# A change to a kernel

A Trainium2 kernel in Tile. Each change is traced through the code before it is run; then its result is given, and at the end why.

## The inputs

From the reference program:

~~~python
D_MODEL = 1024
BATCH = 1
SEQ = 512
DEPTH = 1
DEC_BATCH = 8
DEC_SEQ = 1
PAST_LEN = 4096
PAGE_SIZE = 128
RET_HEADS = 4
RET_DK = 128
RET_DV = 128
GDN_HEADS = 4
GDN_DK = 128
GDN_DV = 128
CONV_W = 4
D_FF = 2816
CHUNK = 64
ROPE_BASE = 10000.0
EPS = 1e-6
RET_QK = RET_HEADS * RET_DK
RET_V = RET_HEADS * RET_DV
GDN_QK = GDN_HEADS * GDN_DK
GDN_V = GDN_HEADS * GDN_DV
CONV_DIM = 2 * GDN_QK + GDN_V
SPLITS = (RET_QK, RET_QK, RET_V, RET_V, CONV_DIM, GDN_V, GDN_HEADS, GDN_HEADS, D_MODEL, D_MODEL)
D_IN = sum(SPLITS)
kernel_name = "hybrid_retention_gdn_macaron_step"
_drawn_inputs = setup_inputs
def setup_inputs(seed: int = 0) -> dict:
    key = jax.random.key(seed)
    ks = iter(jax.random.split(key, 40))
    f32 = jnp.float32
    L = DEPTH
    def nrm(shape, scale):
        return scale * jax.random.normal(next(ks), shape, f32)
    def gain(n):
        return 1.0 + nrm((L, n), 0.02)
    return {
        "x_prompt": nrm((BATCH, SEQ, D_MODEL), 1.0),
        "x_sample": nrm((DEC_BATCH, DEC_SEQ, D_MODEL), 1.0),
        "state_ret": nrm((L, DEC_BATCH, RET_HEADS, RET_DK, RET_DV), 0.1),
        "state_gdn": nrm((L, DEC_BATCH, GDN_HEADS, GDN_DK, GDN_DV), 0.1),
        "state_conv": nrm((L, DEC_BATCH, CONV_W - 1, CONV_DIM), 1.0),
        "ffn1_pre_g": gain(D_MODEL),
        "ffn1_post_g": gain(D_MODEL),
        "ffn1_w_gate": nrm((L, D_MODEL, D_FF), D_MODEL ** -0.5),
        "ffn1_w_up": nrm((L, D_MODEL, D_FF), D_MODEL ** -0.5),
        "ffn1_w_down": nrm((L, D_FF, D_MODEL), D_FF ** -0.5),
        "mix_pre_g": gain(D_MODEL),
        "mix_post_g": gain(D_MODEL),
        "w_in": nrm((L, D_MODEL, D_IN), D_MODEL ** -0.5),
        "ret_norm_g": gain(RET_V),
        "gdn_conv_w": nrm((L, CONV_W, CONV_DIM), CONV_W ** -0.5),
        "gdn_a_log": jnp.log(jax.random.uniform(next(ks), (L, GDN_HEADS), f32, 1.0, 16.0)),
        "gdn_dt_bias": nrm((L, GDN_HEADS), 0.5),
        "gdn_norm_g": gain(GDN_DV),
        "w_ret_branch": nrm((L, RET_V, D_MODEL), RET_V ** -0.5),
        "w_gdn_branch": nrm((L, GDN_V, D_MODEL), GDN_V ** -0.5),
        "w_out": nrm((L, D_MODEL, D_MODEL), D_MODEL ** -0.5),
        "ffn2_pre_g": gain(D_MODEL),
        "ffn2_post_g": gain(D_MODEL),
        "ffn2_w_gate": nrm((L, D_MODEL, D_FF), D_MODEL ** -0.5),
        "ffn2_w_up": nrm((L, D_MODEL, D_FF), D_MODEL ** -0.5),
        "ffn2_w_down": nrm((L, D_FF, D_MODEL), D_FF ** -0.5),
    }
def setup_inputs(seed=0):
    import zlib
    import numpy as np
    out = dict(_drawn_inputs(seed))
    spreads = {}
    factors = {'ffn1_post_g': 3.809,
     'mix_post_g': 10.763,
     'ret_norm_g': 19.582,
     'gdn_norm_g': 25.565,
     'ffn2_pre_g': 17.769,
     'ffn2_post_g': 34.286}
    for name, (base, spread) in spreads.items():
        noise = np.random.default_rng([zlib.crc32(name.encode()), seed]).standard_normal(out[name].shape)
        drawn = base * np.exp(spread * noise) if base else spread * noise
        out[name] = __import__('jax').numpy.asarray(drawn.astype(out[name].dtype))
    for name, factor in factors.items():
        out[name] = (out[name] * factor).astype(out[name].dtype)
    return out
~~~

## The kernel

This version passes the check below. Parts that the changes do not touch are left out, as marked.

~~~python
import numpy as np
import concourse.bass as bass
import concourse.tile as tile
from concourse import mybir
from contextlib import ExitStack
F32 = mybir.dt.float32
F32R = mybir.dt.float32r
AF = mybir.ActivationFunctionType
ALU = mybir.AluOpType
AX = mybir.AxisListType
PSUM = bass.MemoryType.PSUM
DRAM = bass.MemoryType.DRAM
P = 128
D = 1024
KD = D // P
SEQ = 512
DEC = 8
TOK = SEQ + DEC
FF = 2816
KF = FF // P
H = 4
NCH = SEQ // P
CONV_W = 4
PAST = 4096
EPS = 1e-6
DK_SCALE = 128 ** -0.5
HC = TOK // 2
HALVES = ((0, HC), (HC, HC))
PIECES, PW = 4, HC // 4
KH = KD // 2
PAD = CONV_W - 1
TURN = 48
WARM = 9
RAW_BUFS, SPLIT_BUFS, AHEAD = 2, 9, 2
SUM_LAG = 6
SLOTS = 68
PLAIN = {1: 2, 2: 3}
SPLIT_H = 10
V_G1PRE, V_G1POST, V_MPRE, V_MPOST, V_G2PRE, V_G2POST = 0, 8, 16, 24, 32, 40
V_RNORM, V_GNORM, V_CONV, V_ALOG, V_DT = 48, 52, 53, 101, 105
V_COLS = 109
RQ, RK, RV, RG, CQ, CK, CV, GZ, GR, GG, GAB = range(11)
def proj_order():
    order = [(GAB, 0)]
    for group in ((CK, CQ, CV), (RQ, RK, RV), (RG,), (GZ,)):
        order += [(kind, h) for h in range(H) for kind in group]
    for kind in (GR, GG):
        order += [(kind, m) for m in range(KD)]
    return order
# ... lines 50 to 65 left out
SEVEN = ((0, "B11", 0), (2, "T3", 1), (0, "T2", 3), (2, "T4", 4), (1, "B21", 5), (0, "T1", 6), (0, "B22", 9))
def stream(first):
    at = []
    for m in range(first, KF):
        for i, (_, _, place) in enumerate(SEVEN):
            if m == KF - 1 and i == 4:
                place = 6.5
            at.append((7 * m + place, m, i))
    return [(m, i) for _, m, i in sorted(at)]
class Kernel:
    def __init__(self, ctx, tc, a):
        self.tc, self.nc, self.a = tc, tc.nc, a
        nc = tc.nc
        pool = lambda name, **kw: ctx.enter_context(tc.tile_pool(name=name, **kw))
        self.cpool = pool("const", bufs=1)
        self.big = pool("big", bufs=SLOTS)
        self.raw = pool("raw", bufs=RAW_BUFS)
        self.whl = pool("whl", bufs=SPLIT_BUFS)
        self.wk = pool("wk", bufs=2)
        self.sm = pool("small", bufs=8)
        self.ps = pool("ps", bufs=8, space=PSUM)
        self.dram = pool("scratch", bufs=1, space=DRAM)
        self.n = 0
        self.unit_list = units()
        self.group, g, pairs = [], -1, {}
        for u in self.unit_list:
            if u[0] != "seven":
                g += 1
                self.group.append(g)
                continue
            if u[1:3] not in pairs:
                g += 1
                pairs[u[1:3]] = g
            self.group.append(pairs[u[1:3]])
        self.group.append(g + 1)
        self.first_of = {}
        for j, g in enumerate(self.group):
            self.first_of.setdefault(g, j)
        kinds = [u[0] for u in self.unit_list]
        self.on_pool = {kinds.index("win") + n for n in (3, 4)} | {kinds.index("gu2") + 3}
        self.urgent = {kinds.index("win") + 2, kinds.index("gu2") + 2}
        self.loaded = {}
        self.split_done = {}
        self.raw_next = self.split_next = self.use_next = 0
        self.slots_used = 0
        self.freed = []
        self.sums_due = []
        self.hold_sums = True
        self.rooted = False
        self.ahead = 0
        self.tasks = []
        self.share_split = False
        self.hold = False
        self.now = 0
    def spawn(self, gen):
        self.tasks.append([self.now, gen])
    def tick(self):
        self.now += 1
        self.add_sums()
        self.prefetch()
        for t in list(self.tasks):
            if t[0] <= self.now:
                try:
                    t[0] = self.now + (next(t[1]) or 1)
                except StopIteration:
                    self.tasks.remove(t)
    def finish(self):
        while self.tasks:
            self.tick()
    def name(self, s):
        self.n += 1
        return f"{s}_{self.n}"
    def slot(self, name, shape=(P, TOK), dt=F32):
        return self.big.tile(list(shape), dt, tag="b", name=self.name(name))
    def work(self, tag, n):
        bufs = {"t": 2, "s": 2, "u": 3, "v": 1, "q": 2, "c": 1}.get(tag, 1)
        return self.wk.tile([P, n], F32, tag=tag, name=self.name(tag), bufs=bufs)
    def small(self, name, shape):
        return self.sm.tile(list(shape), F32, tag="s", name=self.name(name))
    def const(self, name, shape):
        return self.cpool.tile(list(shape), F32, name=self.name(name))
    def bank(self, name):
        return self.ps.tile([P, 512], F32, tag="p", name=self.name(name))
    def dbank(self, name, n):
        return self.bank(name)[:, 0:n]
    def load_to(self, j):
        nc, a = self.nc, self.a
        while self.raw_next < min(self.group[min(j, len(self.unit_list))] + RAW_BUFS, self.group[-1]):
            u = self.unit_list[self.first_of[self.raw_next]]
            if u[0] == "seven":
                w, m = a[f"gu{u[1]}"], u[2]
                t = self.raw.tile([P, KD, P], F32, tag="raw", name=self.name("raw"))
                s1, s3, a22 = (self.slot(x, (P, KH, P)) for x in ("s1", "s3", "a22"))
                nc.sync.dma_start(out=t, in_=w[2 * m])
                nc.sync.dma_start(out=s1, in_=w[2 * m + 1, :, 0:KH])
                nc.sync.dma_start(out=s3, in_=w[2 * m, :, 0:KH])
                nc.sync.dma_start(out=a22, in_=w[2 * m + 1, :, KH:KD])
                self.sums_due.append((self.now + SUM_LAG, self.raw_next, s1, w[2 * m + 1, :, KH:KD]))
                self.sums_due.append((self.now + SUM_LAG, self.raw_next, s3, w[2 * m + 1, :, 0:KH]))
                t = [t[:, 0:KH], s3, None, a22, t[:, KH:KD], s1, None]
            else:
                kind, m, k0, k1 = u
                t = self.raw.tile([P, k1 - k0, P], F32, tag="raw", name=self.name("raw"))
                nc.sync.dma_start(out=t, in_=a[kind][m, :, k0:k1, :])
            self.loaded[self.raw_next] = t
            self.raw_next += 1
    def add_sums(self, upto=-1):
        while self.sums_due and (self.sums_due[0][0] <= self.now and not self.hold_sums or self.sums_due[0][1] <= upto):
            _, _, out, term = self.sums_due.pop(0)
            self.nc.gpsimd.dma_start(out=out, in_=term, accum_op=ALU.add)
    def cost(self, j):
        return 1 if self.unit_list[j][0] == "seven" else 2
    def prefetch(self, force=False, most=9):
        if self.hold and not force:
            return
        free = SPLIT_BUFS + sum(1 for t in self.freed if force or t + 2 <= self.now)
        last = self.split_next + most
        while self.split_next < min(last, len(self.unit_list)):
            j = self.split_next
            seven = self.cost(j) == 1
            if j >= self.use_next + (8 if seven and self.ahead else self.ahead) or self.slots_used + self.cost(j) > free:
                break
            if seven:
                self.split_seven(j)
            else:
                nk = self.unit_list[j][3] - self.unit_list[j][2]
                self.split(j, [slice(z, z + 2) for z in range(0, nk, 2)] if j in self.urgent else [slice(0, nk)])
            self.load_to(self.split_next)
    def started(self, j):
        self.split_next += 1
        self.slots_used += self.cost(j)
    def split(self, j, parts):
        if j not in self.split_done:
            self.load_to(j)
            nk = self.unit_list[j][3] - self.unit_list[j][2]
            self.split_done[j] = tuple(self.whl.tile([P, nk, P], F32R, tag="w", name=self.name("w" + t)) for t in ("hi", "lo"))
            self.started(j)
        t = self.loaded[self.group[j]]
        hi, lo = self.split_done[j]
        eng = self.nc.gpsimd if j in self.on_pool or self.share_split and j % 2 else self.nc.vector
        for ks in parts:
            self.nc.scalar.copy(hi[:, ks], t[:, ks])
            eng.tensor_tensor(lo[:, ks], t[:, ks], hi[:, ks].bitcast(F32), ALU.subtract)
    def split_seven(self, j):
        nc = self.nc
        self.load_to(j)
        i = self.unit_list[j][3]
        t = self.loaded[self.group[j]]
        if i:
            self.add_sums(self.group[j])
        s2, s4 = 2, 6
        if i == s2:
            t[s2] = self.slot("s2", (P, KH, P))
            nc.vector.scalar_tensor_tensor(out=t[s2], in0=t[5], scalar=-1.0, in1=t[0], op0=ALU.mult, op1=ALU.subtract)
        w = self.whl.tile([P, 2, KH, P], F32R, tag="w", name=self.name("w7"))
        self.split_done[j] = (w[:, 0], w[:, 1])
        self.started(j)
        nc.scalar.copy(w[:, 0], t[i])
        nc.vector.tensor_tensor(w[:, 1], t[i], w[:, 0].bitcast(F32), ALU.subtract)
        if i == 4:
            t[s4] = self.slot("s4", (P, KH, P))
            nc.vector.tensor_tensor(t[s4], t[4], t[s2], ALU.subtract)
    def next_unit(self):
        i = self.use_next
        self.use_next += 1
        self.prefetch()
        if i not in self.split_done:
            self.prefetch(True)
        return self.split_done.pop(i)
    def release(self, n=2):
        self.freed += [self.now] * n
    def passes(self, w, k, xhl, ps, first, last, more=False):
        hi, lo = w
        xh, xl = xhl
        mm = self.nc.tensor.matmul
        mm(ps, hi[:, k, :], xh, start=first, stop=False, skip_group_check=more)
        mm(ps, hi[:, k, :], xl, start=False, stop=False, skip_group_check=more)
        mm(ps, lo[:, k, :], xh, start=False, stop=last, skip_group_check=more)
    def product(self, ws, xs, name, release=1):
        ps = [self.dbank(name, n) for _, n in HALVES]
        steps = [(w, i, k) for w, ks in ws for i, k in enumerate(ks)]
        last = len(steps) - 1
        for s, (w, i, k) in enumerate(steps):
            for hf in range(2):
                while len(xs[hf]) <= k:
                    self.tick()
                self.passes(w, i, xs[hf][k], ps[hf], s == 0, s == last)
            if s == last or steps[s + 1][0] is not w:
                self.release(2 * release)
            self.tick()
        return ps
    def staged(self, jobs, size, xs, name, done, by_k):
        count = 0
        steps = [None] * len(jobs)
        for hf in range(2):
            n = HALVES[hf][1]
            ps = [None] * len(jobs)
            order = [(j, s) for j in range(len(jobs)) for s in range(size)]
            if by_k:
                order = [(j, s) for s in range(size) for j in range(len(jobs))]
            for j, s in order:
                if steps[j] is None:
                    steps[j] = [(w, i, k) for w, ks in jobs[j]() for i, k in enumerate(ks)]
                w, i, k = steps[j][s]
                while len(xs[hf]) <= k:
                    self.tick()
                if ps[j] is None:
                    ps[j] = self.dbank(name, n)
                last = s == size - 1
                self.passes(w, i, xs[hf][k], ps[j], s == 0, last)
                if hf and (last or steps[j][s + 1][0] is not w):
                    self.release()
                count += 1
                if count % 2 == 0:
                    self.tick()
                if last:
                    done(j, hf, ps[j])
    def root(self, ps, n, scale, plus=None):
        m = self.small("ms", [P, n])
        if plus is None:
            self.nc.vector.tensor_scalar(m[0:PW], ps[0:PW, 0:n], scale, EPS, ALU.mult, ALU.add)
        else:
            self.nc.vector.scalar_tensor_tensor(out=m[0:PW], in0=ps[0:PW, 0:n], scalar=scale, in1=plus, op0=ALU.mult, op1=ALU.add)
        r = self.small("rs", [P, n])
        self.nc.gpsimd.tensor_tensor(r[0:PW], m[0:PW], self.mhalf[0:PW].to_broadcast([PW, n]), ALU.pow)
        return m, r
    def sums(self, ps, acc, n):
        for c in range(n):
            self.nc.tensor.matmul(ps[0:PW, c : c + 1], acc[:, c * PW : (c + 1) * PW], self.ones[:, 0:1], start=True, stop=True)
    def spread(self, r):
        pb = self.bank("rb")
        for c in range(PIECES):
            self.nc.tensor.matmul(
                pb[:, c * PW : (c + 1) * PW], r[0:PW, c : c + 1].to_broadcast([PW, P]), self.ident[0:PW, 0:PW], start=True, stop=True
            )
        return pb[:, 0:HC]
    def rstd(self, acc, scale, wait, plus):
        ps = self.bank("ss")
        self.sums(ps, acc, PIECES)
        _, r = self.root(ps, PIECES, scale, plus)
        yield wait
        return self.spread(r)
    def split_x(self, k, hf, gcol):
        nc = self.nc
        c0, n = HALVES[hf]
        x = self.x[k][:, c0 : c0 + n]
        g = self.vec[:, gcol + k : gcol + k + 1]
        t = self.slot("xhl", (P, 2, n), F32R)
        hi, lo = t[:, 0], t[:, 1]
        nc.scalar.activation(hi, x, AF.Copy, scale=g)
        nc.vector.scalar_tensor_tensor(out=lo, in0=x, scalar=g, in1=hi.bitcast(F32), op0=ALU.mult, op1=ALU.subtract)
        return hi, lo
    def square_sum(self, acc, src, hf, first, eng):
        nc = self.nc
        n = HALVES[hf][1]
        if first:
            nc.scalar.activation(acc, src, AF.Square)
        else:
            sq = self.work("s", n)
            nc.scalar.activation(sq, src, AF.Square)
            eng.tensor_tensor(acc, acc, sq, ALU.add)
    def square(self, k, hf, eng):
        c0, n = HALVES[hf]
        x, out = self.x[k][:, c0 : c0 + n], self.sq[k][:, c0 : c0 + n]
        if eng is self.nc.scalar:
            eng.activation(out, x, AF.Square)
        else:
            eng.tensor_tensor(out, x, x, ALU.mult)
    def pre_rms(self, xs, r, plus):
        nc = self.nc
        self.sq = sq = [self.slot("sq") for _ in range(KD)]
        for hf, (c0, n) in enumerate(HALVES):
            cs = slice(c0, c0 + n)
            for k in range(KD):
                while len(xs[hf]) <= k:
                    yield 1
                self.square(k, hf, nc.scalar)
            if hf:
                self.prefetch(True, 1)
            for k in range(1, KD):
                nc.vector.tensor_tensor(sq[0][:, cs], sq[0][:, cs], sq[k][:, cs], ALU.add)
        yield 2
        yield from self.inverse_rms(sq[0], r, plus)
        self.hold = False
    def inverse_rms(self, acc, r, plus):
        nc = self.nc
        ps = self.bank("ss")
        self.sums(ps, acc, 2 * PIECES)
        m, s = self.root(ps, 2 * PIECES, 1.0 / D)
        if plus is not None:
            nc.vector.tensor_scalar(plus[0:PW], m[0:PW], EPS, None, ALU.mult)
        self.rooted = True
        yield 2
        out = self.wk.tile([P, TOK], F32, tag="rb", name=self.name("rb"), bufs=1)
        for hf, (c0, n) in enumerate(HALVES):
            pb = self.spread(s[:, hf * PIECES : (hf + 1) * PIECES])
            if hf:
                nc.vector.tensor_copy(out[:, c0 : c0 + n], pb)
            else:
                nc.scalar.copy(out[:, c0 : c0 + n], pb)
        for hf, (c0, n) in enumerate(HALVES):
            r[hf] = out[:, c0 : c0 + n]
        self.hold_sums = False
    def post(self, y, acc, hf, gnext, xs, r, plus, plus_next):
        nc = self.nc
        c0, n = HALVES[hf]
        cs = slice(c0, c0 + n)
        self.hold = self.hold_sums = gnext is not None
        yield 1
        r2 = yield from self.rstd(acc, 1.0 / D, 2 if gnext is None else 3, plus and plus[0:PW, hf * PIECES : (hf + 1) * PIECES])
        if gnext is None:
            r2s = self.work("u", n)
            nc.scalar.copy(r2s, r2)
            ts = []
            for i in range(KD + 1):
                if i < KD:
                    alone = i in (1, 4)
                    ts.append(self.slot("t", (P, n)))
                    (nc.gpsimd if alone else nc.vector).tensor_tensor(ts[i], y[i][:, cs], r2s if alone else r2, ALU.mult)
                if i:
                    k = i - 1
                    xk = self.x[k][:, cs]
                    (nc.gpsimd if k in (1, 4, 6) else nc.vector).tensor_tensor(xk, xk, ts[k], ALU.add)
                    nc.sync.dma_start(out=self.a["yT"][:, k, cs], in_=xk)
                yield 1
            return
        if not hf:
            self.rooted = False
            self.spawn(self.pre_rms(xs, r, plus_next))
        lag = 2
        for k in range(KD + lag):
            if k < KD:
                t = self.work("t", n)
                nc.vector.tensor_tensor(t, y[k][:, cs], r2, ALU.mult)
                xk = self.x[k][:, cs]
                nc.gpsimd.tensor_tensor(xk, xk, t, ALU.add)
            if k >= lag:
                xs[hf].append(self.split_x(k - lag, hf, gnext))
            yield 1
    def down(self, xin, pieces, gpost, gnext, held, plus=None, plus_next=None, x_from=None):
        nc = self.nc
        y = []
        acc = [self.work(f"acc{hf}", HC) for hf in range(2)]
        xs, r = [[], []], [None, None]
        def evac(d, hf, ps):
            if len(y) <= d:
                y.append(self.slot("y"))
            c0, n = HALVES[hf]
            self.square_sum(acc[hf], ps, hf, d == 0, nc.vector)
            nc.vector.tensor_scalar(y[d][:, c0 : c0 + n], ps, gpost[:, d : d + 1], None, ALU.mult)
            if d == KD - 1:
                self.spawn(self.post(y, acc[hf], hf, gnext, xs, r, plus, plus_next))
        def job():
            ws, k = [], 0
            for cnt in pieces:
                ws.append((self.next_unit(), range(k, k + cnt)))
                k += cnt
            return ws
        for d in range(KD - held):
            if d == 2 and x_from is not None:
                self.x = [self.slot("x") for _ in range(KD)]
                for k in range(KD):
                    nc.sync.dma_start(out=self.x[k], in_=x_from[:, k, :])
            ps = self.product(job(), xin, "dn")
            for hf in range(2):
                evac(d, hf, ps[hf])
        self.staged([job] * held, sum(pieces), xin, "dn", lambda j, hf, ps: evac(KD - held + j, hf, ps), False)
        return xs, r
    def two_first(self, xs, name, by_k):
        banks = [[None, None], [None, None]]
        early = self.slot("early")
        def done(j, hf, ps):
            if j == 0:
                c0, n = HALVES[hf]
                self.nc.scalar.copy(early[:, c0 : c0 + n], ps)
                ps = early[:, c0 : c0 + n]
            banks[j][hf] = ps
        self.staged([lambda: [(self.next_unit(), range(KD))]] * 2, KD, xs, name, done, by_k)
        return banks
    def token_factors(self, xs, gcol, F):
        nc = self.nc
        while len(xs[1]) < KD or not self.rooted:
            yield 1
        tt, stt = nc.vector.tensor_tensor, nc.vector.scalar_tensor_tensor
        for k in range(KH):
            x1, x2 = self.x[k], self.x[k + KH]
            x11, x12, x21, x22 = x1[:, 0:HC], x1[:, HC:TOK], x2[:, 0:HC], x2[:, HC:TOK]
            g1, g2 = (self.vec[:, gcol + z : gcol + z + 1] for z in (k, k + KH))
            ta, tb = self.slot("ta", (P, 2, HC)), self.slot("tb", (P, 2, HC))
            d = self.slot("xd", (P, 2, HC))
            nc.scalar.activation(d[:, 0], x22, AF.Copy, scale=g2)
            tt(d[:, 1], x11, x12, ALU.subtract)
            stt(out=ta[:, 1], in0=x12, scalar=g1, in1=d[:, 0], op0=ALU.mult, op1=ALU.subtract)
            nc.scalar.activation(ta[:, 0], d[:, 1], AF.Copy, scale=g1)
            stt(out=tb[:, 0], in0=x11, scalar=g1, in1=ta[:, 1], op0=ALU.mult, op1=ALU.subtract)
            stt(out=tb[:, 1], in0=x21, scalar=g2, in1=tb[:, 0], op0=ALU.mult, op1=ALU.subtract)
            yield 1
            for t, names in ((ta, ("T1", "T3")), (tb, ("T2", "T4"))):
                hi, lo = self.slot("th", (P, 2, HC), F32R), self.slot("tl", (P, 2, HC), F32R)
                nc.scalar.copy(hi, t)
                tt(lo, t, hi.bitcast(F32), ALU.subtract)
                for z in range(2):
                    F[names[z]].append((hi[:, z], lo[:, z]))
            F["B11"].append(xs[0][k])
            F["B21"].append(xs[0][k + KH])
            F["B22"].append(xs[1][k + KH])
            yield 2
    def seven(self, F, name, banks, i):
        b, tokens, _ = SEVEN[i]
        w = self.next_unit()
# ... lines 476 to 485 left out
    def ffn(self, plain, xs, r, gpre, gpost, gnext, plus, plus_next, x_from):
# ... lines 487 to 490 left out
        F = {x: [] for x in ("B11", "B21", "B22", "T1", "T2", "T3", "T4")}
        def split_h(h):
            hh = self.slot("hh", (P, TOK), F32R)
            hl = self.slot("hl", (P, TOK), F32R)
            nc.scalar.copy(hh, h)
            yield 1
            tt(hl, h, hh.bitcast(F32), ALU.subtract)
            for hf, (c0, n) in enumerate(HALVES):
                hx[hf].append((hh[:, c0 : c0 + n], hl[:, c0 : c0 + n]))
        def hidden(pg, pu):
            h = self.slot("h")
            while r[0] is None or r[1] is None:
                yield 1
            ts = [self.work("t", HC) for _ in range(2)]
            for hf in range(2):
                tt(ts[hf], pg[hf], r[hf], ALU.mult)
            yield 1
            ss = [self.work("s", HC) for _ in range(2)]
            for hf in range(2):
                nc.scalar.activation(ss[hf], ts[hf], AF.Silu)
            yield 1
            for hf, (c0, n) in enumerate(HALVES):
                tt(h[:, c0 : c0 + n], pu[hf], ss[hf], ALU.mult)
            yield 2
            yield from split_h(h)
        def pair(m):
# ... lines 517 to 545 left out
            def first(t):
                yield 1
                s = self.work("s", HC)
                nc.scalar.activation(s, t, AF.Silu)
                yield 1
                tt(h[:, 0:HC], v["c21"], s, ALU.mult)
            def second(t):
                yield 1
                s = self.work("s", HC)
                nc.scalar.activation(s, t, AF.Silu)
                yield 1
                tt(h[:, HC:TOK], v["c22"], s, ALU.mult)
                if m < SPLIT_H:
                    yield 1
                    yield from split_h(h)
                else:
                    hs.append(h)
            return banks, at
        self.spawn(self.token_factors(xs, gpre, F))
        self.spawn(hidden(*self.two_first(xs, "g", True)))
        for m in range(1, plain):
            pg = self.product([(self.next_unit(), range(KD))], xs, "g")
            pu = self.product([(self.next_unit(), range(KD))], xs, "u")
            self.spawn(hidden(pg, pu))
        while r[0] is None or r[1] is None:
            self.tick()
        pairs = {}
        for m, i in stream(plain):
            if m not in pairs:
                pairs[m] = pair(m)
            banks, at = pairs[m]
            self.seven(F, "sv", banks, i)
            at(i)
        def late():
            while len(hx[1]) < SPLIT_H or len(hs) < KF - SPLIT_H:
                yield 1
            for h in hs:
                yield from split_h(h)
                yield 1
        self.spawn(late())
        return self.down(hx, (8, 7, 7), gpost, gnext, 1, plus, plus_next, x_from)
    def run(self):
        nc, a = self.nc, self.a
        c = self.cpool
        warm = c.tile([P, 1], F32, name="warm")
        nc.gpsimd.memset(warm, 0.0)
        nc.scalar.activation(warm, warm, AF.Silu)
        self.vec = c.tile([P, V_COLS], F32, name="vec")
        nc.sync.dma_start(out=self.vec, in_=a["vec"])
        self.x = [self.slot("x") for _ in range(KD)]
        self.ones = c.tile([P, P], F32, name="ones")
        nc.gpsimd.memset(self.ones, 1.0)
        self.mhalf = c.tile([P, 1], F32, name="mhalf")
        nc.gpsimd.memset(self.mhalf, -0.5)
        ps = self.bank("warm")
# ... lines 601 to 605 left out
        self.cst = c.tile([P, 3, P], F32, name="cst")
        nc.sync.dma_start(out=self.cst, in_=a["cst"])
        self.ident, self.triu, self.negm = (self.cst[:, i, :] for i in range(3))
        self.gh = c.tile([P, 16], F32, name="gh")
# ... lines 610 to 612 left out
        xs, r = [[], []], [None, None]
# ... lines 614 to 618 left out
        self.split(2, [slice(0, KD)])
        self.sq = [self.slot("sq") for _ in range(KD)]
        for hf, (sq_eng, add_eng) in enumerate(((nc.gpsimd, nc.gpsimd), (nc.scalar, nc.vector))):
            c0, n = HALVES[hf]
            acc = self.sq[0][:, c0 : c0 + n]
            for k in range(KD):
                self.square(k, hf, sq_eng)
                if k:
                    add_eng.tensor_tensor(acc, acc, self.sq[k][:, c0 : c0 + n], ALU.add)
        self.ahead = AHEAD
        def begin():
            yield 12
            yield from self.inverse_rms(self.sq[0], r, plus1)
        self.spawn(begin())
        xs, r = self.ffn(PLAIN[1], xs, r, V_G1PRE, self.gh[:, 0:8], V_MPRE, plus1, None, a["xT"])
        xs, r = self.mixer(xs, r, plus2)
        x2 = self.dram.tile([P, KD, TOK], F32, name="x2")
        def keep():
            while len(xs[1]) < KD or r[1] is None:
                yield 1
            for k in range(KD):
                nc.sync.dma_start(out=x2[:, k, :], in_=self.x[k])
                yield 1
# ... lines 642 to 644 left out
    def load_first(self):
        nc, a = self.nc, self.a
        t = self.raw.tile([P, KD, P], F32, tag="raw", name=self.name("raw"))
        self.loaded[0] = t
        self.raw_next = 1
        for k in range(0, KD, 2):
            ks = slice(k, k + 2)
            nc.sync.dma_start(out=t[:, ks], in_=a["gu1"][0, :, ks, :])
            for z in (k, k + 1):
                nc.sync.dma_start(out=self.x[z][:, 0:HC], in_=a["xT"][:, z, 0:HC])
        self.load_to(0)
    def evac_r(self, out, ps, r, off=0):
        for hf, (c0, n) in enumerate(HALVES):
            self.nc.vector.tensor_tensor(out[:, off + c0 : off + c0 + n], ps[hf], r[hf], ALU.mult)
    def mixer(self, xs, r, plus_next):
# ... lines 660 to 662 left out
        self.kcol = c.tile([P, H], F32, name="kcol")
        nc.sync.dma_start(out=self.kcol, in_=a["ret_col"])
        def positions():
            self.cos = sl("cos", (P, TOK))
            self.sin = sl("sin", (P, TOK))
            nc.sync.dma_start(out=self.cos, in_=a["rope"][:, 0, :])
            nc.sync.dma_start(out=self.sin, in_=a["rope"][:, 1, :])
            self.dT = sl("dT", (P, H, P))
            nc.sync.dma_start(out=self.dT, in_=a["ret_d"])
            self.grow = sl("grow", (P, H, P))
            nc.sync.dma_start(out=self.grow, in_=a["ret_row"])
            yield 8
            for hf, (c0, n) in enumerate(HALVES):
                for t in (self.cos, self.sin):
                    nc.gpsimd.tensor_tensor(t[:, c0 : c0 + n], t[:, c0 : c0 + n], r[hf], ALU.mult)
# ... lines 678 to 681 left out
        self.cprm = c.tile([P, 12, PAD], F32, name="cprm")
        self.rdec = c.tile([P, 3, H, DEC], F32, name="rdec")
        self.go, self.ro = [None] * H, [None] * H
        self.ohl, self.oparts, self.sgd = {}, {}, {}
        self.on_dec_r = c.tile([P, H, DEC], F32, name="on_dec_r")
        self.on_dec_g = c.tile([P, H, DEC], F32, name="on_dec_g")
        self.turn = 0
        self.gcol = None
        self.dec_done = set()
        tiles, gate, lead = {}, {}, {}
        def project(kind, h):
            if kind == GAB:
                lead[GAB, 0], lead[CK, 0] = self.two_first(xs, "p", True)
                return
            if (kind, h) == (CK, 0):
                return
            ps = self.product([(self.next_unit(), range(KD))], xs, "p")
            if lead:
                lead[kind, h] = ps
                if len(lead) < 4:
                    return
                while r[0] is None or r[1] is None:
                    self.tick()
                self.spawn(self.gates(self.gate_rows(lead[GAB, 0])))
                for kind in (CK, CQ):
                    tiles[kind] = self.conv(lead[kind, 0], kind, 0)
                lead.clear()
                self.share_split = True
                kind = CV
            if (kind, h) == (CK, 1):
                self.spawn(positions())
            if kind in (CQ, CK, CV):
                tiles[kind] = self.conv(ps, kind, h)
                if kind == CV:
                    self.spawn(self.gdn_head(h, tiles[CQ], tiles[CK], tiles[CV]))
                    if h == H - 1:
                        self.spawn(self.decode_gdn())
            elif kind in (RQ, RK):
                tiles[kind] = self.rope(ps, kind, h)
            elif kind == RV:
                v = sl("rv", (P, TOK))
                self.evac_r(v, ps, r)
                nc.gpsimd.tensor_copy(self.rdec[:, 2, h, :], v[:, SEQ:TOK])
                self.spawn(self.ret_head(h, tiles[RQ], tiles[RK], v))
                if h == H - 1:
                    self.spawn(self.decode_ret())
            elif kind in (RG, GZ):
                s = sl("sg", (P, TOK))
                self.evac_r(s, ps, r)
                self.spawn(self.finish_head(kind, h, s))
            else:
                t = sl("gate", (P, TOK))
                self.evac_r(t, ps, r)
                gate[kind, h] = t
                def tanh():
                    yield 2
                    nc.scalar.activation(t, t, AF.Tanh, scale=0.5)
                self.spawn(tanh())
        for kind, h in proj_order()[: -2 * KD]:
            project(kind, h)
        yx, part = [[], []], []
        for out, g in ((RG, GR), (GZ, GG)):
            for m in range(0, KD, 2):
                project(g, m)
                project(g, m + 1)
                if m == 0:
                    while any((out, h) not in self.oparts for h in range(H)) or out not in self.dec_done:
                        self.tick()
                    self.finish_decode(out)
                    ox = [[self.ohl[out, h, hf] for h in range(H)] for hf in range(2)]
# ... lines 752 to 756 left out
        self.share_split = False
        return self.down(yx, (8,), self.vec[:, V_MPOST : V_MPOST + 8], V_G2PRE, 3, None, plus_next)
    def branch(self, g, m, gate, ps, part, yx):
        nc = self.nc
        yield 1
# ... lines 762 to 772 left out
        for hf, (c0, n) in enumerate(HALVES):
# ... lines 774 to 778 left out
        for hf, (c0, n) in enumerate(HALVES):
# ... lines 780 to 786 left out
    def tr(self, out, in_):
        p = in_.shape[0]
        self.nc.tensor.transpose(out, in_, self.ident[0:p, 0:p])
    def gate_rows(self, ps):
        rows = self.slot("rows", (P, TOK))
        for hf, (c0, n) in enumerate(HALVES):
            self.nc.vector.tensor_tensor(rows[0:8, c0 : c0 + n], ps[hf][0:8], self.r[hf][0:8], ALU.mult)
        return rows
    def gates(self, rows):
# ... lines 796 to 801 left out
        ga = c.tile([P, 5, H], F32, name="ga")
        gb = c.tile([P, 5, H], F32, name="gb")
# ... lines 804 to 826 left out
        g = c.tile([P, 5, H], F32, name="gg")
# ... lines 828 to 831 left out
        beta = c.tile([P, 5, H], F32, name="beta")
# ... lines 833 to 846 left out
        self.gcol = c.tile([P, NCH, H], F32, name="gcol")
        nc.vector.tensor_copy(self.gcol, pc[:, 0:16])
        self.dgb = c.tile([P, 2, H, DEC], F32, name="dgb")
        nc.scalar.activation(self.dgb[:, 0], pc[:, 16:48], AF.Exp)
        nc.vector.tensor_copy(self.dgb[:, 1], pc[:, 48:80])
        self.neg_eg = c.tile([P, NCH, H], F32, name="neg_eg")
        nc.scalar.activation(self.neg_eg, self.gcol, AF.Exp)
        nc.vector.tensor_scalar(self.neg_eg, self.neg_eg, -1.0, None, ALU.mult)
        self.ekd = c.tile([P, NCH, H], F32, name="ekd")
    def decays(self, h):
# ... lines 857 to 878 left out
        return eg, dt
    def conv(self, ps, kind, h):
        nc = self.nc
        i = {CQ: 0, CK: 4, CV: 8}[kind] + h
        cin = self.slot("cin", (P, PAD + SEQ))
        nc.vector.memset(cin[:, 0:PAD], 0.0)
        for hf, (c0, n) in enumerate(HALVES):
            n = min(n, SEQ - c0)
            nc.vector.tensor_tensor(cin[:, PAD + c0 : PAD + c0 + n], ps[hf][:, 0:n], self.r[hf][:, 0:n], ALU.mult)
        new = slice(SEQ - HC, HC)
        nc.vector.tensor_tensor(self.cdec[:, i, PAD, :], ps[1][:, new], self.r[1][:, new], ALU.mult)
        nc.gpsimd.tensor_copy(self.cprm[:, i, :], cin[:, SEQ : SEQ + PAD])
        acc = self.slot("cv", (P, SEQ))
        w = self.vec[:, V_CONV + 4 * i : V_CONV + 4 * i + 4]
        nc.scalar.activation(acc, cin[:, 0:SEQ], AF.Copy, scale=w[:, 0:1])
        for j in range(1, CONV_W):
            nc.vector.scalar_tensor_tensor(
                out=acc, in0=cin[:, j : j + SEQ], scalar=w[:, j : j + 1], in1=acc, op0=ALU.mult, op1=ALU.add
            )
        self.spawn(self.silu_later(acc))
        return acc
    def silu_later(self, t):
        yield 5
        self.nc.scalar.activation(t, t, AF.Silu)
    def rope(self, ps, kind, h):
        nc = self.nc
        out = self.slot("rp", (P, TOK))
        for hf, (c0, n) in enumerate(HALVES):
            t = self.work("u", n)
            o = out[:, c0 : c0 + n]
            nc.vector.tensor_tensor(o, ps[hf], self.cos[:, c0 : c0 + n], ALU.mult)
            nc.vector.tensor_tensor(t[0:64], ps[hf][64:128], self.sin[0:64, c0 : c0 + n], ALU.mult)
            nc.vector.tensor_tensor(t[64:128], ps[hf][0:64], self.sin[64:128, c0 : c0 + n], ALU.mult)
            nc.vector.tensor_tensor(o, o, t, ALU.add)
        nc.gpsimd.tensor_copy(self.rdec[:, 0 if kind == RQ else 1, h, :], out[:, SEQ:TOK])
        return out
    def bc(self, col):
        return col.unsqueeze(2).to_broadcast([P, NCH, P])
    def transposed(self, src):
        pt = self.bank("tr")
        for i in range(NCH):
            self.tr(pt[:, i * P : (i + 1) * P], src[:, i * P : (i + 1) * P])
        return pt
# ... lines 922 to 973 left out
    def gdn_head(self, h, q, k, v):
# ... lines 975 to 990 left out
        cols = self.const("cols", [P, 6, NCH])
# ... lines 992 to 1008 left out
        AT = sl("AT", (P, NCH, P))
# ... lines 1010 to 1033 left out
        TT = out[0]
# ... lines 1035 to 1041 left out
        U = AT
        S = sl("S", (P, NCH, P))
# ... lines 1044 to 1084 left out
    def inverse(self, AT, out, eng):
        nc, a = self.nc, self.a
        sl = self.slot
        NB = P // 32
        s1 = self.dram.tile([NB, NCH, 32, 32], F32, tag="s1", name=self.name("s1"), bufs=2)
# ... lines 1090 to 1093 left out
        L = [sl("L", (P, 16, 32)) for _ in range(2)]
# ... lines 1095 to 1112 left out
        s2 = self.dram.tile([NB, NCH, 32, 32], F32, tag="s2", name=self.name("s2"), bufs=2)
# ... lines 1114 to 1117 left out
        TT = sl("TT", (P, NCH, P))
# ... lines 1119 to 1162 left out
    def finish_head(self, kind, h, sg):
# ... lines 1164 to 1166 left out
        sgd = self.cpool.tile([P, DEC], F32, name=self.name("sgd"))
# ... lines 1168 to 1183 left out
        for hf, (c0, n) in enumerate(HALVES):
            self.ohl[kind, h, hf] = (hi[:, c0 : c0 + n], lo[:, c0 : c0 + n])
    def column_sums(self, src, n):
        ps = self.bank("cs")
        self.nc.tensor.matmul(ps[:, 0:n], self.ones, src, start=True, stop=True)
        return ps[:, 0:n]
    def rsqrt(self, src, n, scale, name, out):
        nc = self.nc
        ps = self.bank("cs")
# ... lines 1193 to 1202 left out
    def broadcast_rows(self, cols, name):
        nc = self.nc
        pt = self.bank("tr32")
        self.tr(pt[0:32, 0:P], cols)
        rows = self.slot(name, (32, P))
        nc.vector.tensor_copy(rows, pt[0:32, 0:P])
        d = self.dram.tile([32 * P], F32, name=self.name(name))
        nc.sync.dma_start(out=d.rearrange("(r e) -> r e", e=P), in_=rows)
        return d
    def state_update(self, rows, k, src, decay, out):
        nc = self.nc
        for i in range(8):
# ... lines 1215 to 1217 left out
                out=rb.rearrange("p b e -> p (b e)"), in_=rows[i * 512 : (i + 1) * 512].unsqueeze(0).to_broadcast([P, 512])
            )
            s = self.load_state(src, i)
            yield 13
            decay(s, h, b0)
            yield 4
            for b in range(4):
# ... lines 1225 to 1228 left out
    def load_state(self, src, i):
        h, b0 = i // 2, 4 * (i % 2)
        s = self.slot("sd", (P, 4, P))
        self.nc.sync.dma_start(out=s, in_=src[:, h, b0 : b0 + 4, :])
        return s
    def state_products(self, src, rhs, n):
        nc = self.nc
        acc = self.cpool.tile([P, 32 * n], F32, name=self.name("sp"))
# ... lines 1237 to 1246 left out
    def decode_ret(self):
        nc, c = self.nc, self.cpool
        q, k, v = (self.rdec[:, i] for i in range(3))
        ks = c.tile([P, H, DEC], F32, name="rks")
# ... lines 1251 to 1255 left out
        t = c.tile([P, H, DEC], F32, name="rdo")
# ... lines 1257 to 1264 left out
        sq = self.small("rsq", [P, 32])
# ... lines 1266 to 1273 left out
        def decay(s, h, b0):
            nc.scalar.mul(s, s, 1.0 - 2.0 ** (-5.0 - h))
        yield from self.state_update(rows, ks, self.a["sret"], decay, self.a["srets"])
    def decode_gdn(self):
# ... lines 1278 to 1292 left out
        sq = self.small("gsq", [P, 64])
# ... lines 1294 to 1297 left out
        kq = c.tile([P, H, DEC, 2], F32, name="gkq")
        rs4 = rs.rearrange("p (t h b) -> p t h b", t=2, b=DEC)
        kn = c.tile([P, H, DEC], F32, name="gkn")
# ... lines 1301 to 1309 left out
        u = c.tile([P, H, DEC], F32, name="gu")
# ... lines 1311 to 1313 left out
        o = c.tile([P, H, DEC], F32, name="gdo")
# ... lines 1315 to 1318 left out
        sq = self.small("gosq", [P, H, DEC])
# ... lines 1320 to 1327 left out
        def decay(s, h, b0):
            for b in range(4):
                nc.scalar.activation(s[:, b, :], s[:, b, :], AF.Copy, scale=eg[:, h, b0 + b : b0 + b + 1])
        yield from self.state_update(rows, kn, self.a["sgdn"], decay, self.a["sgdns"])
    def finish_decode(self, kind):
        nc = self.nc
        on = self.on_dec_r if kind == RG else self.on_dec_g
        for h in range(H):
            hi, lo, g = self.oparts[kind, h]
            f = self.small("df", [P, DEC])
            nc.vector.scalar_tensor_tensor(out=f, in0=on[:, h, :], scalar=g, in1=self.sgd[kind, h], op0=ALU.mult, op1=ALU.mult)
            nc.scalar.copy(hi[:, SEQ:TOK], f)
            nc.vector.tensor_tensor(lo[:, SEQ:TOK], f, hi[:, SEQ:TOK].bitcast(F32), ALU.subtract)
# ... lines 1341 to 1346 left out
    def col_tiles(w):
        return w.reshape(w.shape[0] // P, P, w.shape[1] // P, P).transpose(2, 1, 0, 3)
# ... lines 1349 to 1355 left out
    for kind, h in proj_order():
# ... lines 1357 to 1366 left out
    cols = lambda v: v.reshape(-1, P).T
# ... lines 1368 to 1396 left out
OUTS = {
# ... lines 1398 to 1405 left out
def kernel(**inputs):
# ... lines 1407 to 1411 left out
    for k, v in arrays.items():
        a[k] = nc.dram_tensor(f"{k}_in", v.shape, mybir.dt.from_np(v.dtype), kind="ExternalInput").ap()
    for k, s in OUTS.items():
        a[k] = nc.dram_tensor(f"{k}_out", s, F32, kind="ExternalOutput").ap()
# ... lines 1416 to 1432 left out
~~~

## The check

Each version is built for the chip and then run in the instruction-level simulator with its race detector on. The run must end, and the outputs must be finite and agree with the reference within bounds. A version can fail by a data race, a semaphore race, a deadlock, NaN or inf, wrong values, a read of memory that it has not written, or a refusal by the build. The simulator fills memory that was never written with NaN and refuses most reads of bytes that still belong to an earlier tile. Tile gives a tile its slot at its first write; tiles of one tag take their slots in the order in which the code first writes them, while other ready work may be reordered; a deadlock over slots is found when the kernel is built. The race detector takes semaphore waits and drains, with what follows from them, as order. Queue order serves between TensorE's matmuls and transposes, except in the row-tile case below; on another engine it does not order a compute instruction's write after an earlier compute instruction's read, whatever the distance. It also counts as data races, when nothing orders them, two engines on one PSUM bank and 32-partition quadrant, reads included; two matmuls from different row tiles of one tiling mode into one bank and quadrant; and two Pool instructions in which different Q7 cores both read or both write the same 16 partitions, the cores being counted from each operand's start partition. A wait on an engine's compute instruction covers its earlier compute instructions. Most reads of SBUF or PSUM bytes last written under another tensor's name are refused, padding included.

## Change 1, to the kernel above

~~~diff
--- before.py
+++ after.py
@@ -34,7 +34,7 @@
 RAW_BUFS, SPLIT_BUFS, AHEAD = 2, 9, 2
 SUM_LAG = 6
 SLOTS = 68
-PLAIN = {1: 2, 2: 3}
+PLAIN = {1: 3, 2: 4}
 SPLIT_H = 10
 V_G1PRE, V_G1POST, V_MPRE, V_MPOST, V_G2PRE, V_G2POST = 0, 8, 16, 24, 32, 40
 V_RNORM, V_GNORM, V_CONV, V_ALOG, V_DT = 48, 52, 53, 101, 105
@@ -101,9 +101,6 @@
         self.first_of = {}
         for j, g in enumerate(self.group):
             self.first_of.setdefault(g, j)
-        kinds = [u[0] for u in self.unit_list]
-        self.on_pool = {kinds.index("win") + n for n in (3, 4)} | {kinds.index("gu2") + 3}
-        self.urgent = {kinds.index("win") + 2, kinds.index("gu2") + 2}
         self.loaded = {}
         self.split_done = {}
         self.raw_next = self.split_next = self.use_next = 0
@@ -116,6 +113,7 @@
         self.tasks = []
         self.share_split = False
         self.hold = False
+        self.leads = 0
         self.now = 0
     def spawn(self, gen):
         self.tasks.append([self.now, gen])
@@ -183,13 +181,15 @@
         while self.split_next < min(last, len(self.unit_list)):
             j = self.split_next
             seven = self.cost(j) == 1
+            if seven and self.hold_sums and not force:
+                break
             if j >= self.use_next + (8 if seven and self.ahead else self.ahead) or self.slots_used + self.cost(j) > free:
                 break
             if seven:
                 self.split_seven(j)
             else:
                 nk = self.unit_list[j][3] - self.unit_list[j][2]
-                self.split(j, [slice(z, z + 2) for z in range(0, nk, 2)] if j in self.urgent else [slice(0, nk)])
+                self.split(j, [slice(0, nk)])
             self.load_to(self.split_next)
     def started(self, j):
         self.split_next += 1
@@ -202,7 +202,7 @@
             self.started(j)
         t = self.loaded[self.group[j]]
         hi, lo = self.split_done[j]
-        eng = self.nc.gpsimd if j in self.on_pool or self.share_split and j % 2 else self.nc.vector
+        eng = self.nc.gpsimd if self.share_split and j % 2 else self.nc.vector
         for ks in parts:
             self.nc.scalar.copy(hi[:, ks], t[:, ks])
             eng.tensor_tensor(lo[:, ks], t[:, ks], hi[:, ks].bitcast(F32), ALU.subtract)
@@ -229,8 +229,8 @@
         i = self.use_next
         self.use_next += 1
         self.prefetch()
-        if i not in self.split_done:
-            self.prefetch(True)
+        while i not in self.split_done:
+            self.prefetch(True, 1)
         return self.split_done.pop(i)
     def release(self, n=2):
         self.freed += [self.now] * n
@@ -334,19 +334,17 @@
     def pre_rms(self, xs, r, plus):
         nc = self.nc
         self.sq = sq = [self.slot("sq") for _ in range(KD)]
-        for hf, (c0, n) in enumerate(HALVES):
-            cs = slice(c0, c0 + n)
+        for hf in range(2):
             for k in range(KD):
                 while len(xs[hf]) <= k:
                     yield 1
                 self.square(k, hf, nc.scalar)
-            if hf:
-                self.prefetch(True, 1)
-            for k in range(1, KD):
-                nc.vector.tensor_tensor(sq[0][:, cs], sq[0][:, cs], sq[k][:, cs], ALU.add)
-        yield 2
+        for k in range(1, KD):
+            nc.vector.tensor_tensor(sq[0], sq[0], sq[k], ALU.add)
+        while not self.leads:
+            yield 1
+        yield 1
         yield from self.inverse_rms(sq[0], r, plus)
-        self.hold = False
     def inverse_rms(self, acc, r, plus):
         nc = self.nc
         ps = self.bank("ss")
@@ -355,7 +353,8 @@
         if plus is not None:
             nc.vector.tensor_scalar(plus[0:PW], m[0:PW], EPS, None, ALU.mult)
         self.rooted = True
-        yield 2
+        self.hold = False
+        yield 4
         out = self.wk.tile([P, TOK], F32, tag="rb", name=self.name("rb"), bufs=1)
         for hf, (c0, n) in enumerate(HALVES):
             pb = self.spread(s[:, hf * PIECES : (hf + 1) * PIECES])
@@ -371,7 +370,7 @@
         c0, n = HALVES[hf]
         cs = slice(c0, c0 + n)
         self.hold = self.hold_sums = gnext is not None
-        yield 1
+        yield 1 if gnext is None else 2
         r2 = yield from self.rstd(acc, 1.0 / D, 2 if gnext is None else 3, plus and plus[0:PW, hf * PIECES : (hf + 1) * PIECES])
         if gnext is None:
             r2s = self.work("u", n)
@@ -391,6 +390,7 @@
             return
         if not hf:
             self.rooted = False
+            self.leads = 0
             self.spawn(self.pre_rms(xs, r, plus_next))
         lag = 2
         for k in range(KD + lag):
@@ -401,7 +401,11 @@
                 nc.gpsimd.tensor_tensor(xk, xk, t, ALU.add)
             if k >= lag:
                 xs[hf].append(self.split_x(k - lag, hf, gnext))
+            if not hf and k == 1:
+                self.prefetch(True, 1)
             yield 1
+        if not hf:
+            self.prefetch(True, 2)
     def down(self, xin, pieces, gpost, gnext, held, plus=None, plus_next=None, x_from=None):
         nc = self.nc
         y = []
@@ -431,16 +435,33 @@
                 evac(d, hf, ps[hf])
         self.staged([job] * held, sum(pieces), xin, "dn", lambda j, hf, ps: evac(KD - held + j, hf, ps), False)
         return xs, r
-    def two_first(self, xs, name, by_k):
-        banks = [[None, None], [None, None]]
-        early = self.slot("early")
-        def done(j, hf, ps):
-            if j == 0:
-                c0, n = HALVES[hf]
-                self.nc.scalar.copy(early[:, c0 : c0 + n], ps)
-                ps = early[:, c0 : c0 + n]
-            banks[j][hf] = ps
-        self.staged([lambda: [(self.next_unit(), range(KD))]] * 2, KD, xs, name, done, by_k)
+    def first_units(self, xs, name, groups):
+        n = sum(len(g) for g in groups)
+        ws, banks = [None] * n, [[None, None] for _ in range(n)]
+        early = [self.slot("early") for _ in range(n // 2)]
+        for hf, (c0, cols) in enumerate(HALVES):
+            for group in groups:
+                ps = {}
+                for k in range(KD):
+                    for j in group:
+                        if ws[j] is None:
+                            ws[j] = self.next_unit()
+                        while len(xs[hf]) <= k:
+                            self.tick()
+                        if j not in ps:
+                            ps[j] = self.dbank(name, cols)
+                        self.passes(ws[j], k, xs[hf][k], ps[j], k == 0, k == KD - 1)
+                    if len(group) > 1 or k % 2:
+                        self.tick()
+                for j in group:
+                    banks[j][hf] = ps[j]
+                    if hf:
+                        self.release()
+                    else:
+                        banks[j][0] = early[j // 2][:, j % 2 * HC : j % 2 * HC + cols]
+                        self.nc.scalar.copy(banks[j][0], ps[j])
+                if hf:
+                    self.leads += 1
         return banks
     def token_factors(self, xs, gcol, F):
         nc = self.nc
@@ -562,8 +583,10 @@
                     hs.append(h)
             return banks, at
         self.spawn(self.token_factors(xs, gpre, F))
-        self.spawn(hidden(*self.two_first(xs, "g", True)))
-        for m in range(1, plain):
+        lead = self.first_units(xs, "g", ((0,), (1,)) if x_from is self.a["xT"] else ((0, 1), (2, 3)))
+        for j in range(0, len(lead), 2):
+            self.spawn(hidden(*lead[j : j + 2]))
+        for m in range(len(lead) // 2, plain):
             pg = self.product([(self.next_unit(), range(KD))], xs, "g")
             pu = self.product([(self.next_unit(), range(KD))], xs, "u")
             self.spawn(hidden(pg, pu))
@@ -627,7 +650,7 @@
                     add_eng.tensor_tensor(acc, acc, self.sq[k][:, c0 : c0 + n], ALU.add)
         self.ahead = AHEAD
         def begin():
-            yield 12
+            yield 14
             yield from self.inverse_rms(self.sq[0], r, plus1)
         self.spawn(begin())
         xs, r = self.ffn(PLAIN[1], xs, r, V_G1PRE, self.gh[:, 0:8], V_MPRE, plus1, None, a["xT"])
@@ -688,29 +711,17 @@
         self.turn = 0
         self.gcol = None
         self.dec_done = set()
-        tiles, gate, lead = {}, {}, {}
+        tiles, gate, lead = {}, {}, []
         def project(kind, h):
-            if kind == GAB:
-                lead[GAB, 0], lead[CK, 0] = self.two_first(xs, "p", True)
-                return
-            if (kind, h) == (CK, 0):
-                return
-            ps = self.product([(self.next_unit(), range(KD))], xs, "p")
             if lead:
-                lead[kind, h] = ps
-                if len(lead) < 4:
-                    return
-                while r[0] is None or r[1] is None:
-                    self.tick()
-                self.spawn(self.gates(self.gate_rows(lead[GAB, 0])))
-                for kind in (CK, CQ):
-                    tiles[kind] = self.conv(lead[kind, 0], kind, 0)
-                lead.clear()
-                self.share_split = True
-                kind = CV
+                ps = lead.pop(0)
+            else:
+                ps = self.product([(self.next_unit(), range(KD))], xs, "p")
             if (kind, h) == (CK, 1):
                 self.spawn(positions())
-            if kind in (CQ, CK, CV):
+            if kind == GAB:
+                self.spawn(self.gates(self.gate_rows(ps)))
+            elif kind in (CQ, CK, CV):
                 tiles[kind] = self.conv(ps, kind, h)
                 if kind == CV:
                     self.spawn(self.gdn_head(h, tiles[CQ], tiles[CK], tiles[CV]))
@@ -737,6 +748,10 @@
                     yield 2
                     nc.scalar.activation(t, t, AF.Tanh, scale=0.5)
                 self.spawn(tanh())
+        lead += self.first_units(xs, "p", ((0, 1), (2, 3)))
+        while r[0] is None or r[1] is None:
+            self.tick()
+        self.share_split = True
         for kind, h in proj_order()[: -2 * KD]:
             project(kind, h)
         yx, part = [[], []], []
@@ -1218,7 +1233,7 @@
                 out=rb.rearrange("p b e -> p (b e)"), in_=rows[i * 512 : (i + 1) * 512].unsqueeze(0).to_broadcast([P, 512])
             )
             s = self.load_state(src, i)
-            yield 13
+            yield 14
             decay(s, h, b0)
             yield 4
             for b in range(4):
~~~

### Trace

1. The diff, hunk by hunk.
 - `PLAIN` becomes `{1: 3, 2: 4}`: more plain units, fewer seven-product ones.
 - `__init__` drops `on_pool` and `urgent`, and adds `leads`.
 - `prefetch` stops at seven units under `hold_sums` unless forced; `split` gets one part.
 - `next_unit` loops `prefetch(True, 1)`.
 - `pre_rms` adds full-width `sq` and waits for `leads`; `inverse_rms` clears `hold` at the root and yields 4.
 - `post` yields 2, resets `leads`, and forces prefetches.
 - `first_units` replaces `two_first`: tags "w", "p", "b".
 - `ffn`, `begin` (14), `project` and `state_update` (14) follow suit.

2. Removed names. `kinds` fed only `on_pool` and `urgent`, and the diff rewrites both readers. `two_first` was called in `ffn` and in `project`; both calls are replaced. Among printed lines no stale name remains. Whether `units` or `layouts` depend on `PLAIN` in another way is left out; `load_to` indexes `w[2 * m]` and `w[2 * m + 1]` for any m.

3. Can `while i not in self.split_done` spin for ever? It spins only if `slots_used + cost > free`, with `free = 9 + len(freed)` when forced. At entry to `first_units` after a `down`, every unit of the held jobs has met `if hf and (last or ...): self.release()`, so only prefetched units are outstanding. Units 0, 1 and 2 take 6 slots, and unit 3 makes 8 <= 9. Unit 4 would make 10 and is refused by a plain break. Group 0 at hf=1 returns 4 slots, group 1 another 4, which equals what the units took. In ffn1 the count is 2 units plus unit 2 (already split in `run`) and unit 3, again 8. The seven break carries `not force`, so it cannot starve this loop.

4. The forced prefetch in `post`, first half of the mixer's `down` (held=3): 6 slots are in use, so one more unit makes 8 and the next is refused. Each "w" tile therefore takes a slot whose last matmul has already been written in the code. `load_to(self.split_next)` runs after the split, so a raw tile reuses a slot whose split readers are already issued. No slot cycle arises from "w" or "raw".

5. The wait on `leads`. `post` for hf=0 sets `self.leads = 0` before spawning `pre_rms`. The increment comes after a hf=1 group, which needs `xs[1]`, filled later by the other `post`. So no stale count survives and none is lost. `first_units` itself does not wait on r, so group 0 ends and `pre_rms` goes on. `hold` was last set by the hf=1 `post`, before `xs[1]` filled, so clearing it at the root is final.

6. PSUM, 8 banks. Worst case, gu2: hf=0 groups are copied to `early` by `nc.scalar.copy(banks[j][0], ps[j])` and die. At hf=1 two plus two banks stay live. `inverse_rms` adds "ss" and two "rb", making 7. Group 1 takes 8 ticks; `pre_rms` sees `leads` at its first, roots at about the second, and sets r at about the sixth. So the `m=2` product's `pg` makes 6, and `hidden` frees the leads some 3 ticks later, before `pu` is taken. For ffn1, two lead banks, "ss", two "rb" and `pg` make 7. Mixer: 4 leads are emptied by `gate_rows` and `conv` after r is set.

7. Two `hidden` tasks now run in the same tick, and "t" and "s" have 2 slots each. Is that a deadlock? The code writes t0 (two tiles), t1, then s0, s1, then h0, h1. t1 needs t0 freed by the Silu writing s0; s1 needs s0 freed by the product writing h0. The order t0, s0, t1, h0, s1, h1 meets every need. Vector keeps t0, t1, h0, h1 and Scalar s0, s1, as written. A "b" tile of `token_factors` first written between s1 and h0 depends only on x and `vec`, so it is ready and may go ahead. The suspicion fails.

8. Order of `hx`. `w_down` rows demand m order. Both hidden tasks pass the same yields and task 0 stands first in `self.tasks`, so m=0 is appended before m=1 in the tick; m=2 starts after a product. `late` still sees `SPLIT_H` split entries and 12 held ones, so the end-of-stream count of "b" tiles is unchanged.

9. `early` bytes. Each tile has 520 columns; unit j writes `j % 2 * HC` on for 260, all before `hidden` or `conv` reads `banks[j][0]`. Pairs 0/1 and 2/3 fill both halves. Vector then reads SBUF or PSUM inputs at partition 0, so no two SBUF inputs start in different quadrants, a hazard the Trainium skill's VectorE page describes. `rope`, which shifts partitions of `ps`, never gets a lead: the first four in `proj_order` are GAB, CK0, CQ0, CV0, exactly the popped list.

10. `pre_rms`: the full-width add reads 520 columns of `sq[k]`; `square` wrote 0:260 and 260:520 in the two loops before it. PW=65 and 8 pieces cover 520. Nothing unwritten is read.

11. "b" slots, 68. In ffn1's `down`, hx 44, y 8 and x 8 make 60 when `post` starts. `xhl` and `sq` now begin a tick later, while the last job frees two hx tiles per k. One extra `early` comes when y and hx are dead. In `state_update` one rb and one `sd` per loop live a tick longer; the mixer's total cannot be formed from the printed lines.

12. Pool work: `split` uses gpsimd only under `share_split`, on SBUF operands from partition 0, so each core keeps its own partitions and PSUM is not touched. `share_split` is set once r exists, and the previous order of gates, CK, CQ, CV is kept.

13. Weighing. No certain fault was found. The riskiest new access is the lead banks held at hf=1 while the root uses three more; `banks[j][0] = early[...]` closes it by leaving only four live. The remaining risk is slot pressure in the mixer, with its unseen lines. The forecast is a pass.

Verdict before the run: it passes the check (chance of passing: 77 in 100).

### Result

The version deadlocked.

~~~text
DeadlockException: Deadlock detected!
Tile s_1908_11775 (needed by I-11777, InstActivation from kernel.py::531) is waiting for a slot of tag 's' of pool 'wk' (bufs=2); all of that tag's slots are held by s_1906_11771, s_1907_11772.
Tile raw_1923_11853 (needed by I-11857, InstDMACopy from kernel.py::157) is waiting for a slot of tag 'raw' of pool 'raw' (bufs=2); all of that tag's slots are held by raw_1870_11643, raw_1902_11762.
If the tiles on a line above must be live at the same time, raise bufs= for their tag or give some of them another tag.
  line 1431, in kernel: with tile.TileContext(nc) as tc, ExitStack() as ctx:
~~~

## Trying a fix

The Silu at line 531 in `hidden` wants `s_1908`, while `s_1906` and `s_1907` hold both "s" slots. Only ffn2 spawns two `hidden` tasks together: one tick writes both `ss` pairs, the next both `h`. Between them `token_factors` issues `d[:, 0]` on Scalar behind the stuck Silu; Vector's `ta[:, 1]` reads it, and h0 follows on Vector. By the count of ticks, its k=3 turn falls there. h0 alone frees the first pair, so the circle closes; step 7 cleared it by letting `d` overtake. `raw_1923` (line 157) follows: likely, `raw_1870` awaits a Scalar copy behind that Silu. The four-lead `first_units` call set it off. One repair is to issue h0 before the second pair; a one-tick lag also puts the second "t" pair behind the first Silu.

~~~diff
--- before.py
+++ after.py
@@ -519,8 +519,10 @@
             for hf, (c0, n) in enumerate(HALVES):
                 hx[hf].append((hh[:, c0 : c0 + n], hl[:, c0 : c0 + n]))
-        def hidden(pg, pu):
+        def hidden(pg, pu, lag=0):
             h = self.slot("h")
             while r[0] is None or r[1] is None:
                 yield 1
+            if lag:
+                yield lag
             ts = [self.work("t", HC) for _ in range(2)]
             for hf in range(2):
@@ -586,5 +588,5 @@
         lead = self.first_units(xs, "g", ((0,), (1,)) if x_from is self.a["xT"] else ((0, 1), (2, 3)))
         for j in range(0, len(lead), 2):
-            self.spawn(hidden(*lead[j : j + 2]))
+            self.spawn(hidden(*lead[j : j + 2], j // 2))
         for m in range(len(lead) // 2, plain):
             pg = self.product([(self.next_unit(), range(KD))], xs, "g")
~~~

The code now writes t0, then s0 and t1, then h0 and s1, then h1, so each reused slot waits only for work already issued. The lag follows the wait on `r`, so it also holds if `r` comes late. Four leads and `pg` make six banks, and h1 is issued before `pu`; `hx` keeps its order. The mixer was already scheduled. What remains is the unseen rest of ffn2 and the simulated run. Chance of passing: 83 in 100.

The patched version passed the check.

The run confirms that a one-tick lag ends the deadlock; the patched version was not run on a chip. It does not single out `token_factors` as the closing link: that rests on the count of ticks. That ffn2 takes the four-lead form rests on a call in left-out lines. For the check the patch cures the fault. Issuing h0 before the second pair is one repair, not the only possible one: the message also offers a larger `bufs` or another tag, neither of which was tried here. The patch keeps the four leads and gives up the lockstep of the two `hidden` tasks.

## Why change 1 failed

A tile gets its slot at its first write, and a tag's tiles are first written in code order; `work` gives "s" 2 buffers. Under `tc.manual_schedule()`, which keeps each engine's instructions in code order, the release of a full pair must not depend on anything issued on the same engine behind the write that waits for it. Formerly `two_first` fed one `hidden`, and later ones came two products apart, so a pair was released before the next was asked for.

On a chip. The build stops while the instructions are being ordered, so no program exists and nothing reaches a chip.

The trace in hindsight. Step 7 went wrong. It asked the right question, then closed it with "The order t0, s0, t1, h0, s1, h1 meets every need". That is the order which the patched version writes into the code; the step took it as one that reordering would supply. It looked at one kind of "b" tile and let that move past a blocked Silu with "is ready and may go ahead".

The printed code shows what can lie between. `tick` calls `self.prefetch()` before the tasks, and `token_factors` is spawned before `hidden`. Setting out the Scalar and Vector work of those two ticks would have shown the cycle.

Step 8 noted that both tasks "pass the same yields", yet used it only for the order of `hx`. Step 4 cleared "raw" from split order alone; the message lists it, likely as a consequence.

To carry over. When a change starts two copies of a generator on the same tick, count the tiles of each tag they write before the first release, against `bufs`. If they exceed it, write out each engine's queue, other tasks' instructions included, up to the releasing one.
